# Later turning of the next expert's rows in the first wide MoE pass, with per-pass round tables

A Trainium2 kernel in raw Bass, reviewed for correctness before it was run.

## The reference

~~~python
import math
import jax, jax.numpy as jnp
from jax import lax
import numpy as np
D_MODEL = 1024
BATCH = 1
SEQ = 512
DEPTH = 2
CHUNK = 64
Q_BLOCK = 128
EPS = 1e-6
ROPE_THETA = 10000.0
CONV_DIM = D_MODEL
CONV_W = 3
SSD_HEADS = 16
SSD_HEAD_DIM = 64
SSD_DIM = SSD_HEADS * SSD_HEAD_DIM
SSD_GROUPS = 2
SSD_STATE = 64
SSD_CONV_W = 4
SSD_CONV_DIM = SSD_DIM + 2 * SSD_GROUPS * SSD_STATE
IN_EVEN = 3 * CONV_DIM + SSD_DIM + SSD_CONV_DIM + SSD_HEADS
MIX_EVEN = CONV_DIM + SSD_DIM
DIFF_HEADS = 8
DIFF_HEAD_DIM = 64
D_FF = 2816
N_EXPERTS = 8
TOP_K = 2
MOE_BLOCK = 128
N_EVEN = (DEPTH + 1) // 2
N_ODD = DEPTH // 2
kernel_name = "hybrid_conv_ssd_diffattn_moe_trunk"
def rmsnorm(x, g):
    xf = x.astype(jnp.float32)
    xf = xf * lax.rsqrt(jnp.mean(xf * xf, axis=-1, keepdims=True) + EPS)
    return (xf * g.astype(jnp.float32)).astype(x.dtype)
def causal_dwconv(x, w):
    k, c = w.shape
    return lax.conv_general_dilated(
        x, w.astype(x.dtype)[:, None, :], window_strides=(1,), padding=[(k - 1, 0)],
        dimension_numbers=("NWC", "WIO", "NWC"), feature_group_count=c)
def swiglu(x, w_gate, w_up, w_down):
    return (jax.nn.silu(x @ w_gate) * (x @ w_up)) @ w_down
def ssd_scan(x, dt, a, bm, cm):
    b, s, g, r, p = x.shape
    n = bm.shape[-1]
    nc = s // CHUNK
    x = x.reshape(b, nc, CHUNK, g, r, p)
    dt = dt.reshape(b, nc, CHUNK, g, r)
    bm = bm.reshape(b, nc, CHUNK, g, n)
    cm = cm.reshape(b, nc, CHUNK, g, n)
    xdt = x * dt[..., None]
    a_cs = jnp.cumsum(jnp.moveaxis(dt * a, 2, -1), axis=-1)
    idx = jnp.arange(CHUNK)
    tri = idx[:, None] >= idx[None, :]
    seg = a_cs[..., :, None] - a_cs[..., None, :]
    decay = jnp.exp(jnp.where(tri, seg, -jnp.inf))
    cb = jnp.einsum("bclgn,bcsgn->bcgls", cm, bm)
    y_diag = jnp.einsum("bcgrls,bcsgrp->bclgrp", cb[:, :, :, None] * decay, xdt)
    decay_states = jnp.exp(a_cs[..., -1:] - a_cs)
    xw = xdt * jnp.moveaxis(decay_states, -1, 2)[..., None]
    states = jnp.einsum("bclgn,bclgrp->bcgrpn", bm, xw)
    chunk_decay = jnp.exp(a_cs[..., -1])
    def step(h, inp):
        st, dec = inp
        return h * dec[..., None, None] + st, h
    h0 = jnp.zeros((b, g, r, p, n), x.dtype)
    _, prev = lax.scan(step, h0, (jnp.moveaxis(states, 1, 0), jnp.moveaxis(chunk_decay, 1, 0)))
    prev = jnp.moveaxis(prev, 0, 1)
    y_off = jnp.einsum("bclgn,bcgrpn->bclgrp", cm, prev) * jnp.moveaxis(jnp.exp(a_cs), -1, 2)[..., None]
    return (y_diag + y_off).reshape(b, s, g, r, p)
def conv_ssd_mixer(h, w_in, conv_w, ssd_conv_w, ssd_conv_b, dt_bias, a_log, d_skip, ssd_norm_g, w_out):
    b, s, _ = h.shape
    proj = h @ w_in
    cuts = np.cumsum([CONV_DIM, CONV_DIM, CONV_DIM, SSD_DIM, SSD_CONV_DIM]).tolist()
    bg, cg, hv, z, xbc, dt_raw = jnp.split(proj, cuts, axis=-1)
    y_a = bg * causal_dwconv(cg * hv, conv_w)
    xbc = jax.nn.silu(causal_dwconv(xbc, ssd_conv_w) + ssd_conv_b.astype(xbc.dtype))
    xs, bm, cm = jnp.split(xbc, [SSD_DIM, SSD_DIM + SSD_GROUPS * SSD_STATE], axis=-1)
    r = SSD_HEADS // SSD_GROUPS
    f32 = jnp.float32
    dt = jax.nn.softplus(dt_raw.astype(f32) + dt_bias.astype(f32))
    a = -jnp.exp(a_log.astype(f32))
    xs5 = xs.astype(f32).reshape(b, s, SSD_GROUPS, r, SSD_HEAD_DIM)
    y = ssd_scan(xs5, dt.reshape(b, s, SSD_GROUPS, r), a.reshape(SSD_GROUPS, r),
                 bm.astype(f32).reshape(b, s, SSD_GROUPS, SSD_STATE),
                 cm.astype(f32).reshape(b, s, SSD_GROUPS, SSD_STATE))
    y = y + d_skip.astype(f32).reshape(SSD_GROUPS, r)[:, :, None] * xs5
    y = y.reshape(b, s, SSD_DIM) * jax.nn.silu(z.astype(f32))
    yg = y.reshape(b, s, SSD_GROUPS, SSD_DIM // SSD_GROUPS)
    yg = yg * lax.rsqrt(jnp.mean(yg * yg, axis=-1, keepdims=True) + EPS)
    y_b = (yg.reshape(b, s, SSD_DIM) * ssd_norm_g.astype(f32)).astype(h.dtype)
    return jnp.concatenate([y_a, y_b], axis=-1) @ w_out
def rope_tables(seq):
    inv = 1.0 / (ROPE_THETA ** (jnp.arange(0, DIFF_HEAD_DIM, 2, dtype=jnp.float32) / DIFF_HEAD_DIM))
    ang = jnp.arange(seq, dtype=jnp.float32)[:, None] * inv[None, :]
    return jnp.cos(ang), jnp.sin(ang)
def apply_rope(x, cos, sin):
    xf = x.astype(jnp.float32)
    half = xf.shape[-1] // 2
    x1, x2 = xf[..., :half], xf[..., half:]
    c, s_ = cos[None, :, None, :], sin[None, :, None, :]
    return jnp.concatenate([x1 * c - x2 * s_, x2 * c + x1 * s_], axis=-1).astype(x.dtype)
def diff_attention(h, w_qkv, q_norm, k_norm, lam_q1, lam_k1, lam_q2, lam_k2, sub_norm, w_o, lambda_init, cos, sin):
    b, s, _ = h.shape
    q, k, v = jnp.split(h @ w_qkv, 3, axis=-1)
    q = apply_rope(rmsnorm(q.reshape(b, s, 2 * DIFF_HEADS, DIFF_HEAD_DIM), q_norm), cos, sin)
    k = apply_rope(rmsnorm(k.reshape(b, s, 2 * DIFF_HEADS, DIFF_HEAD_DIM), k_norm), cos, sin)
    v = v.reshape(b, s, DIFF_HEADS, 2 * DIFF_HEAD_DIM)
    q = jnp.transpose(q, (0, 2, 1, 3))
    k = jnp.transpose(k, (0, 2, 1, 3))
    v = jnp.transpose(v, (0, 2, 1, 3))
    f32 = jnp.float32
    lam = (jnp.exp(jnp.sum(lam_q1.astype(f32) * lam_k1.astype(f32)))
           - jnp.exp(jnp.sum(lam_q2.astype(f32) * lam_k2.astype(f32))) + lambda_init)
    scale = 1.0 / math.sqrt(DIFF_HEAD_DIM)
    outs = []
    for q0 in range(0, s, Q_BLOCK):
        q1 = q0 + Q_BLOCK
        qb, kb, vb = q[:, :, q0:q1], k[:, :, :q1], v[:, :, :q1]
        sc = jnp.einsum("bhqd,bhkd->bhqk", qb, kb).astype(f32) * scale
        qpos = jnp.arange(q0, q1)
        kpos = jnp.arange(q1)
        mask = (kpos[None, :] // CHUNK) <= (qpos[:, None] // CHUNK)
        p = jax.nn.softmax(jnp.where(mask, sc, -jnp.inf), axis=-1)
        p = p.reshape(b, DIFF_HEADS, 2, Q_BLOCK, q1)
        a = p[:, :, 0] - lam * p[:, :, 1]
        outs.append(jnp.einsum("bhqk,bhkd->bhqd", a.astype(v.dtype), vb))
    o = jnp.concatenate(outs, axis=2)
    o = rmsnorm(o, sub_norm) * (1.0 - lambda_init)
    o = jnp.transpose(o, (0, 2, 1, 3)).reshape(b, s, DIFF_HEADS * 2 * DIFF_HEAD_DIM)
    return o @ w_o
def moe_swiglu(h, w_router, w_gate_e, w_up_e, w_down_e):
    b, s, d = h.shape
    t = b * s
    xf = h.reshape(t, d)
    logits = (xf @ w_router).astype(jnp.float32)
    top_logit, top_idx = lax.top_k(logits, TOP_K)
    gates = jax.nn.softmax(top_logit, axis=-1)
    flat_e = top_idx.reshape(-1)
    flat_tok = jnp.repeat(jnp.arange(t, dtype=jnp.int32), TOP_K)
    flat_g = gates.reshape(-1)
    order = jnp.argsort(flat_e)
    se, st, sg = flat_e[order], flat_tok[order], flat_g[order]
    counts = jnp.bincount(flat_e, length=N_EXPERTS)
    starts = jnp.cumsum(counts) - counts
    padded = (counts + MOE_BLOCK - 1) // MOE_BLOCK * MOE_BLOCK
    pends = jnp.cumsum(padded)
    pstarts = pends - padded
    n_assign = t * TOP_K
    dest = pstarts[se] + (jnp.arange(n_assign) - starts[se])
    cap = n_assign + N_EXPERTS * MOE_BLOCK
    n_blocks = cap // MOE_BLOCK
    slot_tok = jnp.full((cap,), t, jnp.int32).at[dest].set(st)
    slot_gate = jnp.zeros((cap,), jnp.float32).at[dest].set(sg)
    block_e = jnp.minimum(jnp.searchsorted(pends, jnp.arange(n_blocks) * MOE_BLOCK, side="right"), N_EXPERTS - 1)
    xpad = jnp.concatenate([xf, jnp.zeros((1, d), xf.dtype)], axis=0)
    xb = xpad[slot_tok].reshape(n_blocks, MOE_BLOCK, d)
    def expert_block(args):
        xblk, e = args
        return swiglu(xblk, w_gate_e[e], w_up_e[e], w_down_e[e])
    yb = lax.map(expert_block, (xb, block_e)).reshape(cap, d)
    out = jnp.zeros((t + 1, d), jnp.float32).at[slot_tok].add(yb.astype(jnp.float32) * slot_gate[:, None])
    return out[:t].astype(h.dtype).reshape(b, s, d)
def setup_inputs(seed: int = 0) -> dict:
    key = jax.random.key(seed)
    ks = iter(jax.random.split(key, 48))
    f32 = jnp.float32
    def normal(shape, scale):
        return jax.random.normal(next(ks), shape, f32) * scale
    def gain(shape):
        return 1.0 + normal(shape, 0.02)
    D, F, E = D_MODEL, D_FF, N_EXPERTS
    dt0 = jnp.exp(jax.random.uniform(next(ks), (N_EVEN, SSD_HEADS), f32) * (math.log(0.1) - math.log(0.001)) + math.log(0.001))
    inp = {
        "x": normal((BATCH, SEQ, D), 1.0),
        "even_norm_mix": gain((N_EVEN, D)),
        "even_w_in": normal((N_EVEN, D, IN_EVEN), D ** -0.5),
        "even_conv_w": normal((N_EVEN, CONV_W, CONV_DIM), CONV_W ** -0.5),
        "ssd_conv_w": normal((N_EVEN, SSD_CONV_W, SSD_CONV_DIM), SSD_CONV_W ** -0.5),
        "ssd_conv_b": normal((N_EVEN, SSD_CONV_DIM), 0.02),
        "ssd_dt_bias": dt0 + jnp.log(-jnp.expm1(-dt0)),
        "ssd_a_log": jnp.log(jax.random.uniform(next(ks), (N_EVEN, SSD_HEADS), f32, 1.0, 16.0)),
        "ssd_d": gain((N_EVEN, SSD_HEADS)),
        "ssd_norm_g": gain((N_EVEN, SSD_DIM)),
        "even_w_out": normal((N_EVEN, MIX_EVEN, D), MIX_EVEN ** -0.5),
        "even_norm_ffn": gain((N_EVEN, D)),
        "ffn_w_gate": normal((N_EVEN, D, F), D ** -0.5),
        "ffn_w_up": normal((N_EVEN, D, F), D ** -0.5),
        "ffn_w_down": normal((N_EVEN, F, D), F ** -0.5),
        "odd_norm_mix": gain((N_ODD, D)),
        "attn_w_qkv": normal((N_ODD, D, 3 * D), D ** -0.5),
        "attn_q_norm": gain((N_ODD, DIFF_HEAD_DIM)),
        "attn_k_norm": gain((N_ODD, DIFF_HEAD_DIM)),
        "attn_lambda_q1": normal((N_ODD, DIFF_HEAD_DIM), 0.1),
        "attn_lambda_k1": normal((N_ODD, DIFF_HEAD_DIM), 0.1),
        "attn_lambda_q2": normal((N_ODD, DIFF_HEAD_DIM), 0.1),
        "attn_lambda_k2": normal((N_ODD, DIFF_HEAD_DIM), 0.1),
        "attn_sub_norm": gain((N_ODD, 2 * DIFF_HEAD_DIM)),
        "attn_w_o": normal((N_ODD, D, D), D ** -0.5),
        "odd_norm_ffn": gain((N_ODD, D)),
        "moe_w_router": normal((N_ODD, D, E), D ** -0.5),
        "moe_w_gate": normal((N_ODD, E, D, F), D ** -0.5),
        "moe_w_up": normal((N_ODD, E, D, F), D ** -0.5),
        "moe_w_down": normal((N_ODD, E, F, D), F ** -0.5),
    }
    return inp
def reference(x, even_norm_mix, even_w_in, even_conv_w, ssd_conv_w, ssd_conv_b, ssd_dt_bias, ssd_a_log,
              ssd_d, ssd_norm_g, even_w_out, even_norm_ffn, ffn_w_gate, ffn_w_up, ffn_w_down,
              odd_norm_mix, attn_w_qkv, attn_q_norm, attn_k_norm, attn_lambda_q1, attn_lambda_k1,
              attn_lambda_q2, attn_lambda_k2, attn_sub_norm, attn_w_o, odd_norm_ffn,
              moe_w_router, moe_w_gate, moe_w_up, moe_w_down):
    cos, sin = rope_tables(x.shape[1])
    for layer in range(DEPTH):
        i = layer // 2
        if layer % 2 == 0:
            h = rmsnorm(x, even_norm_mix[i])
            x = x + conv_ssd_mixer(h, even_w_in[i], even_conv_w[i], ssd_conv_w[i], ssd_conv_b[i],
                                   ssd_dt_bias[i], ssd_a_log[i], ssd_d[i], ssd_norm_g[i], even_w_out[i])
            h = rmsnorm(x, even_norm_ffn[i])
            x = x + swiglu(h, ffn_w_gate[i], ffn_w_up[i], ffn_w_down[i])
        else:
            lambda_init = 0.8 - 0.6 * math.exp(-0.3 * layer)
            h = rmsnorm(x, odd_norm_mix[i])
            x = x + diff_attention(h, attn_w_qkv[i], attn_q_norm[i], attn_k_norm[i], attn_lambda_q1[i],
                                   attn_lambda_k1[i], attn_lambda_q2[i], attn_lambda_k2[i], attn_sub_norm[i],
                                   attn_w_o[i], lambda_init, cos, sin)
            h = rmsnorm(x, odd_norm_ffn[i])
            x = x + moe_swiglu(h, moe_w_router[i], moe_w_gate[i], moe_w_up[i], moe_w_down[i])
    return x
_drawn_inputs = setup_inputs
def setup_inputs(seed=0):
    import zlib
    import numpy as np
    out = dict(_drawn_inputs(seed))
    spreads = {}
    factors = {'ssd_norm_g': 2.799,
     'even_norm_ffn': 2.736,
     'attn_q_norm': 3.157,
     'attn_k_norm': 4.298,
     'attn_lambda_q1': 3.038,
     'attn_lambda_k1': 3.929,
     'attn_lambda_k2': 3.842,
     'attn_sub_norm': 21.672,
     'odd_norm_ffn': 8.0}
    for name, (base, spread) in spreads.items():
        noise = np.random.default_rng([zlib.crc32(name.encode()), seed]).standard_normal(out[name].shape)
        drawn = base * np.exp(spread * noise) if base else spread * noise
        out[name] = __import__('jax').numpy.asarray(drawn.astype(out[name].dtype))
    for name, factor in factors.items():
        out[name] = (out[name] * factor).astype(out[name].dtype)
    return out
~~~

## The kernel before

This version passed the check below.

Parts that the change does not touch are left out, as marked.

~~~python
import math
import numpy as np
import concourse.bass as bass
from concourse import mybir
F32 = mybir.dt.float32
F32R = mybir.dt.float32r
BF16 = mybir.dt.bfloat16
I32 = mybir.dt.int32
U32 = mybir.dt.uint32
ALU = mybir.AluOpType
ACT = mybir.ActivationFunctionType
AX = mybir.AxisListType
P = 128
D = 1024
SEQ = 512
NT = SEQ // P
KD = D // P
EPS = 1e-6
LINE = 1024
INFO = 8
ROW = D + INFO
NO_TOKEN = 1024.0
SSD_HEADS, SSD_HD, SSD_N = 16, 64, 64
GROUP_HEADS = SSD_HEADS // 2
XBC_TILES = (D + 4 * SSD_N) // P
COL_CG, COL_HV, COL_Z, COL_XBC = D, 2 * D, 3 * D, 4 * D
COL_END = 4 * D + XBC_TILES * P + SSD_HEADS
HEADS, HD = 16, 64
PAIRS = HEADS // 2
SCALE = 1.0 / math.sqrt(HD)
LAMBDA_INIT = 0.8 - 0.6 * math.exp(-0.3)
MASKED = 1e30
FF = 2816
FT = FF // P
HALF_FT = FT // 2
HALF_UNITS = (HALF_FT + 1) // 2
E = 8
GROUP = 32
CAP = 160
FREE = 132
SMALL = 4
WIDE = E - SMALL
RESTS = WIDE + 1
RANK_WIDTHS = (CAP,) + (FREE,) * WIDE + (P,) * (SMALL - 1)
EXTRA = 7
MAXPASS = E + EXTRA
ROUNDS = FT // 2
WSLOTS = 4
S_CHUNKS = 6
S_RAW = 8
S_HL = 6
S_AHEAD = 5
S_UNITS = 3 * (FT // 4 * 4 + FT % 4)
S_LOADS = S_UNITS // 2
RAW_SLOTS = 4
HL_SLOTS = 4
AHEAD = 3
UNIT = KD * P
U_XBC = 0
U_DT = U_XBC + XBC_TILES
U_Z = U_DT + 1
U_A = U_Z + 8
U_OUT = U_A + 3 * KD
U_FF = U_OUT + 16
FF_HALF = 2 * HALF_FT + 2 * HALF_UNITS
U_QKV = U_FF + 2 * FF_HALF
U_WO = U_QKV + 24
N_UNITS = U_WO + 8
G_Z, G_OUT, G_DOWN, G_QKV, G_WO = 0, 2, (4, 5), 8, 15
HID_BANK = (4, 0)
TURN_BANK = (4, 4, 0, 4, 0)
FIRST_BANK = (0, 0, 4)
R_CONV, R_SCONV, R_SBIAS = 0, 3 * KD, 3 * KD + 4 * XBC_TILES
R_GAIN = R_SBIAS + XBC_TILES
R_FIRST = R_GAIN + KD
N_COLS = R_FIRST + KD
def build_trunk(nc, t, h_slots):
# ... lines 78 to 153 left out
    ps = nc.alloc_psum_tensor("ps", [P, 8, 512], F32)
# ... lines 155 to 159 left out
    def sem(name):
        sems[name] = nc.alloc_semaphore(name)
# ... lines 162 to 199 left out
    N = len(items)
    VALUE_STEP = 3
    O_STEP = 22
    TURN_O, SCORE = 1, 4
# ... lines 204 to 237 left out
    assert o <= NT * D * 4 + 24576
    gate_in, up_in, down_in = ([sem(f"{name}_in{s}") for s in range(WSLOTS)] for name in ("wg", "wu", "wd"))
    w_router, o = place("w_router", [P, KD, GROUP], F32, scratch + 57344)
    rt, o = place("rt", [P, 640], F32, o)
# ... lines 242 to 1601 left out
def build_experts(nc, out, h_slots, acc_evac, soft_end, x_sb, sem, place, ps, gain, gain_in, ident, ones, t_incl, stat,
# ... lines 1603 to 1633 left out
    s_lo = [place(f"s_lo{i}", [P, 1024], F32R, w_home[2 + i // 3] + 8192 * (i % 3) + 4096)[0] for i in range(S_HL)]
    s_silu, o_s = place("s_silu", [P, 2, 512], F32, 4 * NT * D * 4)
    s_hid, o_s = place("s_hid", [P, 2, 512], F32, o_s)
    xT_rest, o_s = place("xT_rest", [P, KD, CAP2], F32, o_s)
    assert o_s <= 4 * NT * D * 4 + 2 * KD * CAP * 4
    s_hid_hi, o_s = place("s_hid_hi", [P, 2, 512], F32R, o_hid)
    s_hid_lo, o_s = place("s_hid_lo", [P, 2, 512], F32R, o_s)
    s_x1_hi, o_s = place("s_x1_hi", [P, KD, P], F32R, o_s)
    rest_silu, o_s = place("rest_silu", [P, 2, P], F32, o_s)
    rest_hid, o_s = place("rest_hid", [P, P], F32, o_s)
    rest_hidT, o_s = place("rest_hidT", [P, 2, P], F32, o_s)
    assert o_s <= o_hid + (FT + 2) * CAP * 4
    s_x1_lo, _ = place("s_x1_lo", [P, KD, P], F32R, scratch + 65536 - D * 4)
    s_x0_hi, o_s = place("s_x0_hi", [P, KD, P], F32R, 8 * NT * D * 4)
    s_x0_lo, _ = place("s_x0_lo", [P, KD, P], F32R, o_s)
    s_x_hi, s_x_lo = (s_x0_hi, s_x1_hi), (s_x0_lo, s_x1_lo)
    def cut(lo, n):
        return rt[:, lo:lo + n]
    table_spare, logits, tops = cut(8, 4), cut(16, 32), cut(48, 32)
    chosen, onehot = cut(80, 8), cut(96, 64)
    sel, rank, cnt = cut(160, 32), cut(192, 32), cut(224, 8)
    more, end, first_more = cut(232, 8), cut(240, 8), cut(248, 8)
    slot_f, gate, iota_e, iota_w, ones8 = cut(256, 8), cut(264, 8), cut(272, 8), cut(280, 16), cut(296, 8)
    key, sorted_key = cut(304, 8), cut(312, 8)
    work, gdiff = cut(320, 64), cut(384, 12)
    pass_e, pos = cut(400, 8), cut(416, 8)
    width_e, base_e, delta_e, over = cut(424, 8), cut(432, 8), cut(440, 8), cut(600, 32)
    steps, first_e, back_no = cut(448, 128), cut(88, 8), cut(632, 8)
    swap, keep, top_g, mine = cut(576, 4), cut(580, 4), cut(584, 8), cut(592, 4)
    slot_i, extra_i = idx[:, 0:8], idx[:, 16:17]
    token_f, part_no, extra_no, lower = cut(396, 4), cut(596, 1), cut(597, 1), cut(598, 1)
    gate_diff, gate_exp, sel_made, ranked = sem("gate_diff"), sem("gate_exp"), sem("sel_made"), sem("ranked")
    routing, scattered = sem("routing"), sem("scattered")
    ORDER_MADE, PICK_MADE, EXTRAS_MADE, SLOTS_MADE = 1, 2, 3, 4
    rows_got, pool_step = sem("rows_got"), sem("pool_step")
    x_turned, x_copied, xT_made = sem("x_turned"), sem("x_copied"), sem("xT_made")
    tile_done, silu_done, hid_made = sem("tile_done"), sem("silu_done"), sem("hid_made")
    down_done, acc_read = sem("down_done"), sem("acc_read")
    y_turned, y_copied = sem("y_turned"), sem("y_copied")
    first_in, info_got = sem("first_in"), sem("info_got")
    out_begun, sums_got, sums_made, sums_stored = sem("out_begun"), sem("sums_got"), sem("sums_made"), sem("sums_stored")
    places_ready, picked = sem("places_ready"), sem("picked")
    xT_started = sem("xT_started")
    s_in = [sem(f"s_in{i}") for i in range(S_RAW)]
    s_high, s_low, s_used = sem("s_high"), sem("s_low"), sem("s_used")
    s_x_high, s_x_low = sem("s_x_high"), sem("s_x_low")
    s_silu_done, s_hid_made, s_hid_turned = sem("s_silu_done"), sem("s_hid_made"), sem("s_hid_turned")
    s_hid_high, s_hid_low = sem("s_hid_high"), sem("s_hid_low")
    s_y_copied, last_got, last_made = sem("s_y_copied"), sem("last_got"), sem("last_made")
    def rows_through(w):
        return 32 * min(w, RESTS) + 16 * max(0, w - RESTS)
    def infos_through(w):
        return 2 * min(w, RESTS) + max(0, w - RESTS)
    def sums_through(w):
        return 2 * min(w, RESTS) + max(0, min(w, E - 1) - RESTS)
    def small_x_turned(t):
        return 2 * WIDE + 1 + t + min(t, 1)
    def main_uses(s):
        return (WIDE * ROUNDS - s + WSLOTS - 1) // WSLOTS
    def extra_uses(s):
        return (ROUNDS - s + WSLOTS - 1) // WSLOTS
    def chunk_units(r):
        return 4 if r < S_CHUNKS - 1 else FT % 4
    def gate_unit(t, r):
        return t * S_UNITS + sum(2 * chunk_units(q) + (chunk_units(q - 1) if q else 0) for q in range(r))
    def up_unit(t, r):
        return gate_unit(t, r) + chunk_units(r)
    def down_unit(t, r):
        return up_unit(t, r + 1) + chunk_units(r + 1) if r + 1 < S_CHUNKS else (t + 1) * S_UNITS - chunk_units(r)
    def chunk_end(u):
        ends = [f(0, r) + chunk_units(r) for r in range(S_CHUNKS) for f in (gate_unit, up_unit, down_unit)]
        return min(e for e in ends if e > u)
    def chunk_banks(t, r):
        return (4, 5) if t == 0 or r % 2 == 0 else (2, 3)
    def turned_bank(t, r):
        return 6 if t == 0 else 6 + r % 2
    def same_banks(t, r):
        return (t == 0 and r > 0) or (t == 1 and r == 0)
    def wait_low(eng, u):
        eng.wait_ge(s_low, u + 1)
    def low_part(eng, u):
        eng.wait_ge(s_high, u + 1)
        return eng.tensor_tensor(s_lo[u % S_HL][:], s_raw[u // 2 % S_RAW][:, u % 2, :], s_hi[u % S_HL][:].bitcast(F32),
                                 ALU.subtract)
    def n_extra(eng):
        return eng.value_load(extra_i[0:1, :], min_val=0, max_val=EXTRA)
    @block.sync
    def _(sp):
        def load_rows(w):
            sp.dma_start(x_rows[:], h_slots[bass.ds(w * CAP, P), :]).then_inc(rows_got, 16)
            sp.dma_start(x_rows2[0:CAP2, :], h_slots[bass.ds(w * CAP + P, CAP2), :]).then_inc(rows_got, 16)
        def load_small_rows(w):
            sp.dma_start(x_rows[:], h_slots[w * CAP:w * CAP + P, :]).then_inc(rows_got, 16)
        def load_small(t):
            w = WIDE + t
            e = sp.value_load(pass_t[0:1, 0, w:w + 1], min_val=0, max_val=E - 1)
            w_gate, w_up, w_down = t_moe
            def load(u, src, n):
                q = u // 2
                if q in (0, 3):
                    sp.wait_ge(down_done, WIDE * ROUNDS - 3 + q // 3)
                if q == 6:
                    sp.wait_ge(out_begun, 16 * NT)
                if q >= S_RAW and 2 * (q - S_RAW) < S_UNITS:
                    sp.wait_ge(s_used, chunk_end(2 * (q - S_RAW)))
                elif q >= S_RAW:
                    wait_low(sp, 2 * (q - S_RAW) + 1)
                sp.dma_start(s_raw[q % S_RAW][:].rearrange("p a (b n) -> p (a b) n", n=n),
                             src.rearrange("(k p) n -> p k n", p=P)).then_inc(s_in[q % S_RAW], 16)
            for r in range(S_CHUNKS):
                c = slice(512 * r, min(512 * r + 512, FT * P))
                for u0, weight in ((gate_unit(t, r), w_gate), (up_unit(t, r), w_up)):
                    if r < S_CHUNKS - 1:
                        load(u0, weight[e, 0:D // 2, c], 512)
                        load(u0 + 2, weight[e, D // 2:D, c], 512)
                    else:
                        load(u0, weight[e, :, c], 256)
                for q in ((r - 1,) if 1 <= r < S_CHUNKS - 1 else (r - 1, r) if r else ()):
                    for i in range(0, chunk_units(q), 2):
                        b = 4 * q + i
                        load(down_unit(t, q) + i, w_down[e, b * P:(b + 2) * P, :], D)
                if r == 0 and t + 1 < SMALL:
                    sp.wait_ge(x_turned, small_x_turned(t))
                    sp.wait_ge(info_got, infos_through(w + 1))
                    load_small_rows(w + 1)
        sp.wait_ge(routing, ORDER_MADE)
        for w in range(WIDE):
            e = sp.value_load(pass_t[0:1, 0, w:w + 1], min_val=0, max_val=E - 1)
            for r in range(ROUNDS):
                u = w * ROUNDS + r
                if u >= WSLOTS:
                    sp.wait_ge(down_done, u - WSLOTS + 1)
                load_expert_round(sp, e, r, u % WSLOTS)
                if r == (WSLOTS if w else WSLOTS + 2):
                    if w == 0:
                        sp.wait_ge(scattered, 16 * 2 * NT)
                        sp.dma_start(first_info[:, 0, :], h_slots[0:P, D:ROW]).then_inc(first_in, 16)
                        sp.dma_start(first_info[0:CAP2, 1, :], h_slots[P:CAP, D:ROW]).then_inc(first_in, 16)
                    else:
                        sp.wait_ge(info_got, infos_through(w + 1))
                    sp.wait_ge(x_turned, w * 2 + 2)
                    load_rows(w + 1)
                if w == 1 and r < NT:
                    if r == 0:
                        sp.wait_ge(acc_evac, 48)
                    sp.dma_start(out_rows[r * P:(r + 1) * P, :], x_sb[:, r, :]).then_inc(out_begun, 16)
        for t in range(SMALL):
            load_small(t)
        sp.wait_ge(routing, EXTRAS_MADE)
        n = n_extra(sp)
        with sp.Fori(0, EXTRA) as x:
            with sp.If(x < n):
                e = sp.value_load(pass_t[0:1, 0, bass.ds(x + E, 1)], min_val=0, max_val=E - 1)
                sp.wait_ge(x_turned, x * 2 + (2 * RESTS + SMALL - 1))
                sp.wait_ge(info_got, x * 2 + infos_through(E))
                load_rows(x + E)
                sp.wait_ge(s_used, SMALL * S_UNITS)
                for r in range(ROUNDS):
                    sp.wait_ge(down_done, x * ROUNDS + (WIDE * ROUNDS + max(0, r - WSLOTS + 1)))
                    load_expert_round(sp, e, r, r % WSLOTS)
        sp.wait_ge(sums_stored, n * 32 + rows_through(E))
        sp.sem_inc(pool_step, 1)
    @block.tensor
    def _(pe):
        def keep_clock(n, bank):
            for _ in range(n):
                pe.matmul(ps[:, bank, :], ident[:], x_sb[:, 0, 0:512], start=True, stop=True)
        keep_clock(2, 1)
        pe.wait_ge(sel_made, 1)
        pe.matmul(ps[:, 7, 64:96], ones[:], sel, start=True, stop=True)
        pe.matmul(ps[:, 7, 0:32], t_incl[:], sel, start=True, stop=False, skip_group_check=True)
        for u in range(1, NT):
            mm = pe.matmul(ps[:, 7, 8 * u:32], ones[:], sel[:, 0:32 - 8 * u], start=False, stop=(u == NT - 1),
                           skip_group_check=True)
        mm.then_inc(ranked, 1)
        keep_clock(3, 0)
        pe.wait_ge(h_made, NT)
        pe.wait_ge(routing, PICK_MADE)
        for k in range(KD):
            for tt in range(NT):
                mm = pe.matmul(ps[:, k // 3, (k % 3) * CAP:(k % 3) * CAP + FREE], h_tok[:, tt, k * P:(k + 1) * P],
                               pick[:, tt, 0:FREE], start=(k % 3 == 0 and tt == 0), stop=(tt == NT - 1),
                               skip_group_check=True)
# ... lines 1817 to 1820 left out
            for k in range(KD):
                mm = pe.transpose(ps[:, 6 + k // 4, (k % 4) * P:(k % 4 + 1) * P], x_rows[:, k * P:(k + 1) * P],
                                  ident[:])
            mm.then_inc(x_turned, 1)
        def turn_x_rest(bank=6):
            for k in range(KD):
                mm = pe.transpose(ps[:, bank, k * CAP2:(k + 1) * CAP2], x_rows2[0:CAP2, k * P:(k + 1) * P],
                                  ident[0:CAP2, 0:CAP2])
            mm.then_inc(x_turned, 1)
        def turn_y(lo, n, bank=6):
            for k in range(KD):
                mm = pe.transpose(ps[0:n, bank + k // 4, (k % 4) * P:(k % 4 + 1) * P], yT[:, k, lo:lo + n], ident[:])
            mm.then_inc(y_turned, 1)
        def hidden_tile(f, bank, s, width, first=False):
            c = (f % 2) * P
            for i in range(2):
                for k in range(KD):
                    if first and i == 0 and k == 6:
                        pe.wait_ge(xT_made, 1)
                    mm = pe.matmul(ps[:, bank, i * CAP:i * CAP + width], w_slots[s][i][:, k, c:c + P],
                                   xT[:, k, 0:width], start=(k == 0), stop=(k == KD - 1))
            mm.then_inc(tile_done, 1)
        def down(r, s, width):
            for f in (2 * r, 2 * r + 1):
                for d in range(KD):
                    mm = pe.matmul(ps[:, d // 3, (d % 3) * CAP:(d % 3) * CAP + width],
                                   w_slots[s][2][:, f % 2, d * P:(d + 1) * P], hid[:, f, 0:width],
                                   start=(f == 0 and d % 3 == 0), stop=(f == FT - 1), skip_group_check=True)
            mm.then_inc(down_done, 1)
        def main_pass(w, width):
            def hidden(f):
                u, g = w * ROUNDS + f // 2, w * FT + f
                s = u % WSLOTS
                if f % 2 == 0:
                    pe.wait_ge(gate_in[s], 16 * (u // WSLOTS + 1))
                    pe.wait_ge(up_in[s], 16 * (u // WSLOTS + 1))
                if g >= 3:
                    pe.wait_ge(hid_made, g - 2)
                hidden_tile(f, 3 + g % 3, s, width, g == 0)
            def down_round(r):
                u = w * ROUNDS + r
                pe.wait_ge(hid_made, w * FT + 2 * r + 2)
                pe.wait_ge(down_in[u % WSLOTS], 16 * (u // WSLOTS + 1))
                down(r, u % WSLOTS, width)
            if w:
                pe.wait_ge(xT_made, w + 1)
            else:
                pe.wait_ge(xT_started, 2)
            for r in range(ROUNDS):
                if r == 8:
                    if w + 1 < WIDE:
                        pe.wait_ge(x_copied, w * 2 + 3)
                    else:
                        pe.wait_ge(s_x_low, 2)
                hidden(2 * r)
                hidden(2 * r + 1)
                if r == 1 and w >= 1:
                    pe.wait_ge(acc_read, w)
                    pe.wait_ge(x_copied, w * 2 + 2)
                    turn_y(0, P)
                if r == 2 and w >= 1:
                    pe.wait_ge(y_copied, w * 2 - 1)
                    turn_y(P, CAP2)
                if r == 6:
                    if w >= 1:
                        pe.wait_ge(y_copied, w * 2)
                    pe.wait_ge(rows_got, 32 * (w + 1))
                    turn_x_main()
                if r == 8:
                    turn_x_rest()
                if r >= 1:
                    down_round(r - 1)
            down_round(ROUNDS - 1)
        def small_pass(t):
            xh, xl = s_x_hi[t % 2], s_x_lo[t % 2]
            def products(out, sh, sl, u, cut, first, last):
                wh, wl = s_hi[u % S_HL][:, cut], s_lo[u % S_HL][:, cut]
                pe.matmul(out, sh, wh, start=first, stop=False, skip_group_check=True)
                pe.matmul(out, sh, wl, start=False, stop=False, skip_group_check=True)
                return pe.matmul(out, sl, wh, start=False, stop=last, skip_group_check=True)
            def rest_hidden(u0, r, half):
                n = 512 if r < S_CHUNKS - 1 else 256
                for i in range(chunk_units(r)):
                    for j in range(1024 // n):
                        k = 1024 // n * i + j
                        for c in range(n // P):
                            mm = pe.matmul(ps[GROUP * c:GROUP * c + GROUP, (3, 7)[half], 0:P], xT_rest[:, k, :],
                                           s_raw[(u0 + i) // 2 % S_RAW][:, i % 2, n * j + P * c:n * j + P * c + P],
                                           start=(k == 0), stop=(k == KD - 1), skip_group_check=True)
                return mm
            def rest_down(u0, r):
                for f in range(chunk_units(r)):
                    for c in range(4):
                        mm = pe.matmul(ps[GROUP * c:GROUP * c + GROUP, 2, 0:256],
                                       rest_hidT[:, r % 2, GROUP * f:GROUP * f + GROUP],
                                       s_raw[(u0 + f) // 2 % S_RAW][:, f % 2, 256 * c:256 * c + 256],
                                       start=(r == 0 and f == 0), stop=(4 * r + f == FT - 1), skip_group_check=True)
                return mm
            def hidden_cols(u0, r, bank, half, then=None):
                n = 512 if r < S_CHUNKS - 1 else 256
                per = 1024 // n
                for i in range(chunk_units(r)):
                    wait_low(pe, u0 + i)
                    for j in range(per):
                        k = per * i + j
                        mm = products(ps[:, bank, 0:n], xh[:, k, :], xl[:, k, :], u0 + i, slice(n * j, n * j + n),
                                      k == 0, k == KD - 1)
                    if t == 0 and i == chunk_units(r) - 1:
                        mm = rest_hidden(u0, r, half)
                    mm.then_inc(s_used, 1)
                    if then and i == (chunk_units(r) - 1 if t == 0 else min(2, chunk_units(r) - 1)):
                        then()
            def turn_hidden(r):
                g = t * S_CHUNKS + r
                pe.wait_ge(s_hid_made, g + 1)
                if g >= 2:
                    pe.wait_ge(s_hid_low, g - 1)
                if r == 2 or r == 3:
# ... lines 1939 to 2003 left out
        def extra_pass(x):
# ... lines 2005 to 2010 left out
            for r in range(ROUNDS):
                s = r % WSLOTS
                there = x * (16 * extra_uses(s)) + 16 * (main_uses(s) + r // WSLOTS + 1)
                pe.wait_ge(gate_in[s], there)
                pe.wait_ge(up_in[s], there)
# ... lines 2016 to 2031 left out
    def _(act):
# ... lines 2033 to 2119 left out
                                     ACT.Copy)
            ins.then_inc(y_copied, 1)
            act.wait_ge(y_copied, 2 * WIDE + 1)
            act.activation(y_rows2[0:CAP2, :], y_rows2[0:CAP2, :], ACT.Copy, scale=rest_info[0:CAP2, WIDE % 3, 1:2]
                           ).then_inc(y_copied, 1)
        def small_y_copy(t, dst):
            w = WIDE + t
            act.wait_ge(s_used, (t + 1) * S_UNITS)
            act.wait_ge(info_got, infos_through(w + 1))
            if w < E - 1:
                act.wait_ge(sums_made, sums_through(w))
            for h in range(2):
                act.activation(dst[:, 512 * h:512 * h + 512], ps[:, h, :], ACT.Copy,
                               scale=pass_info[:, w % 3, 1:2]).then_inc(s_y_copied, 1)
        for w in range(WIDE):
            for f in range(FT):
                g = w * FT + f
                act.wait_ge(tile_done, g + 1)
                if g >= 2:
                    act.wait_ge(hid_made, g - 1)
                gate_act(f, 3 + g % 3)
                if f == 4 and w >= 1:
                    copy_wide_main(w - 1)
                if f == 6 and w >= 1:
                    copy_wide_rest(w - 1)
                if f == 14 and w + 1 == WIDE:
                    small_x_high(0)
        for t in range(SMALL):
            small_pass(t)
        small_y_copy(SMALL - 1, last_rows)
        act.wait_ge(routing, EXTRAS_MADE)
        n = n_extra(act)
        with act.Fori(0, EXTRA) as x:
            with act.If(x < n):
                for f in range(FT):
                    act.wait_ge(tile_done, x * FT + (WIDE * FT + f + 1))
                    act.wait_ge(hid_made, x * FT + (WIDE * FT + f - 1))
                    gate_act(f, 3 + f % 3)
                act.wait_ge(y_turned, x * 2 + (2 * WIDE + 1))
                act.wait_ge(info_got, x * 2 + (infos_through(E) + 2))
                act.wait_ge(sums_made, x * 2 + sums_through(E))
                copy_y(y_rows, P, pass_info[:, 3, 1:2])
                act.wait_ge(y_turned, x * 2 + (2 * WIDE + 2))
                copy_y(y_rows2, CAP2, rest_info[:, 3, 1:2], 3)
    @block.gpsimd
    def _(pool):
        pool.iota(place_no[:], [[1, CAP]], base=1, channel_multiplier=0, allow_small_or_imprecise_dtypes=True)
        pool.drain().then_inc(places_ready, 1)
        pool.wait_ge(routing, SLOTS_MADE)
        pool.wait_ge(tile_done, 5)
        for j in range(2 * NT):
            pool.indirect_dma_start(h_slots, bass.IndirectOffsetOnAxis(ap=slot_i[:, j:j + 1], axis=0),
                                    h_tok[:, j % NT, :], None).then_inc(scattered, 16)
        def token_of(rows, i, n):
            return bass.IndirectOffsetOnAxis(ap=rows[0:n, i, 0:1].bitcast(I32), axis=0)
        def fetch(sums, rows, i, n):
            pool.indirect_dma_start(sums[0:n, :], None, out_rows, token_of(rows, i, n), bounds_check=SEQ - 1,
                                    oob_is_err=False).then_inc(sums_got, 16)
        def send(sums, rows, i, n):
            pool.indirect_dma_start(out_rows, token_of(rows, i, n), sums[0:n, :], None, bounds_check=SEQ - 1,
                                    oob_is_err=False).then_inc(sums_stored, 16)
        def add(sums, got, n):
            pool.tensor_tensor(sums[0:n, :], sums[0:n, :], got[0:n, :], ALU.add).then_inc(sums_made, 1)
        pool.wait_ge(out_begun, 16 * NT)
        for w in range(E - 1):
            pool.wait_ge(info_got, infos_through(w + 1))
            if w:
                pool.wait_ge(sums_stored, rows_through(w))
            fetch(sum_rows, pass_info, w % 3, P)
            if w < RESTS:
                fetch(sum_rows2, rest_info, w % 3, CAP2)
            pool.wait_ge(sums_got, rows_through(w + 1))
            if w < WIDE:
                pool.wait_ge(y_copied, 2 * w + 1)
                add(sum_rows, y_rows, P)
                pool.wait_ge(y_copied, 2 * w + 2)
                add(sum_rows2, y_rows2, CAP2)
                pool.wait_ge(sums_made, 2 * w + 2)
            else:
                pool.wait_ge(s_y_copied, 2 * (w - WIDE + 1))
                add(sum_rows, y_rows, P)
                if w < RESTS:
                    pool.wait_ge(y_copied, 2 * RESTS)
                    add(sum_rows2, y_rows2, CAP2)
                pool.wait_ge(sums_made, sums_through(w + 1))
            send(sum_rows, pass_info, w % 3, P)
            if w < RESTS:
                send(sum_rows2, rest_info, w % 3, CAP2)
        pool.wait_ge(routing, EXTRAS_MADE)
        n = n_extra(pool)
        with pool.Fori(0, EXTRA) as x:
            with pool.If(x < n):
                pool.wait_ge(info_got, x * 2 + (infos_through(E) + 2))
                pool.wait_ge(sums_stored, x * 32 + rows_through(E - 1))
                pool.sem_inc(pool_step, 1)
                fetch(sum_rows, pass_info, 3, P)
                fetch(sum_rows2, rest_info, 3, CAP2)
                pool.wait_ge(sums_got, x * 32 + (rows_through(E - 1) + 32))
                pool.wait_ge(y_copied, x * 2 + (2 * RESTS + 2))
# ... lines 2219 to 2231 left out
    def _(dve):
# ... lines 2233 to 2403 left out
        def small_pass(t):
            def hidden_low(r):
                g = t * S_CHUNKS + r
                n = chunk_units(r) * P
                dve.wait_ge(s_hid_high, g + 1)
                dve.tensor_tensor(s_hid_lo[:, r % 2, 0:n], ps[:, turned_bank(t, r), 0:n], s_hid_hi[:, r % 2, 0:n].bitcast(F32),
                                  ALU.subtract).then_inc(s_hid_low, 1)
            for r in range(S_CHUNKS):
                g = t * S_CHUNKS + r
                n = 512 if r < S_CHUNKS - 1 else 256
                if t == 0 and r == 0:
                    low_parts(2)
                    dve.wait_ge(down_done, WIDE * ROUNDS)
                    copy_acc()
                low_parts(up_unit(t, r) - 1 + S_AHEAD)
                if r >= 1:
                    hidden_low(r - 1)
                low_parts(up_unit(t, r) + chunk_units(r) - 1 + S_AHEAD)
                dve.wait_ge(s_used, up_unit(t, r) + chunk_units(r))
                dve.wait_ge(s_silu_done, g + 1)
                if g >= 2:
                    dve.wait_ge(s_hid_turned, g - 1)
                if t == 0:
                    m = GROUP * chunk_units(r)
                    dve.tensor_tensor(rest_hid[0:m, :], ps[0:m, 7, 0:P], rest_silu[0:m, r % 2, :], ALU.mult)
                dve.tensor_tensor(s_hid[:, r % 2, 0:n], ps[:, chunk_banks(t, r)[1], 0:n], s_silu[:, r % 2, 0:n], ALU.mult
                                  ).then_inc(s_hid_made, 1)
                if r == 2 and 0 < t < SMALL - 1:
                    small_x_low(t + 1)
                    main_info(WIDE + t + 1)
                if r == S_CHUNKS - 1:
                    low_parts(down_unit(t, r - 1) + S_AHEAD)
                    hidden_low(r)
                if r >= 1:
                    low_parts(down_unit(t, r - 1) + chunk_units(r - 1) - 1 + S_AHEAD)
                if t == 0 and r == 2:
                    small_x_low(1)
                    main_info(WIDE + 1)
        def add_last_rows():
            dve.wait_ge(last_got, 16)
            for h in range(2):
                dve.wait_ge(s_y_copied, 2 * (SMALL - 1) + h + 1)
                c = slice(512 * h, 512 * h + 512)
                dve.tensor_tensor(last_sums[:, c], last_rows[:, c], last_sums[:, c], ALU.add).then_inc(last_made, 1)
        for w in range(WIDE):
            for f in range(FT):
                g = w * FT + f
                dve.wait_ge(silu_done, g + 1)
                weigh_up(f, 3 + g % 3)
                if f == 14 and w + 1 < WIDE:
                    dve.wait_ge(x_turned, w * 2 + 3)
                    copy_x_main(xT_next)
                    if w == 0:
                        dve.wait_ge(first_in, 32)
                        read_info(pass_info, 0, first_info[:, 0, :], P, 0)
                        read_info(rest_info, 0, first_info[:, 1, :], CAP2, P)
                    main_info(w + 1)
                if f == 14 and w + 1 == WIDE:
                    small_x_low(0)
                    main_info(WIDE)
                if f == 18:
                    dve.wait_ge(x_turned, w * 2 + 4)
                    if w + 1 < WIDE:
                        copy_x_rest(xT_next).then_inc(x_copied, 1)
                    else:
                        dve.tensor_copy(xT_rest[:], ps[:, 6, 0:KD * CAP2].rearrange("p (a b) -> p a b", a=KD)
                                        ).then_inc(x_copied, 1)
                    rest_of_info(w + 1)
            if w + 1 < WIDE:
                dve.drain()
                dve.tensor_copy(xT[:], xT_next[:]).then_inc(xT_made, 1)
                dve.wait_ge(down_done, (w + 1) * ROUNDS)
                copy_acc()
        for t in range(SMALL):
            small_pass(t)
        n = n_extra(dve)
        with dve.Fori(0, EXTRA) as x:
            with dve.If(x < n):
                dve.wait_ge(x_turned, x * 2 + (2 * RESTS + SMALL))
                copy_x_main(xT)
                dve.wait_ge(x_turned, x * 2 + (2 * RESTS + SMALL + 1))
                copy_x_rest(xT, 3).then_inc(x_copied, 1)
                dve.drain().then_inc(xT_made, 1)
                dve.wait_ge(sums_stored, x * 32 + rows_through(E - 1))
                read_info(pass_info, 3, x_rows[:, D:ROW], P, extra_no)
                dve.tensor_scalar(extra_no, extra_no, -float(P), None, ALU.add)
                dve.drain()
                read_info(rest_info, 3, x_rows2[:, D:ROW], CAP2, extra_no)
                dve.tensor_scalar(extra_no, extra_no, -float(CAP2), None, ALU.add)
                dve.drain()
                for f in range(FT):
                    dve.wait_ge(silu_done, x * FT + (WIDE * FT + f + 1))
                    weigh_up(f, 3 + f % 3)
                dve.wait_ge(down_done, x * ROUNDS + (WIDE + 1) * ROUNDS)
                copy_acc()
        add_last_rows()
    block.__exit__(None, None, None)
INPUTS = ["x", "even_norm_mix", "even_w_in", "even_conv_w", "ssd_conv_w", "ssd_conv_b", "ssd_dt_bias", "ssd_a_log",
          "ssd_d", "ssd_norm_g", "even_w_out", "even_norm_ffn", "ffn_w_gate", "ffn_w_up", "ffn_w_down",
          "odd_norm_mix", "attn_w_qkv", "attn_q_norm", "attn_k_norm", "attn_lambda_q1", "attn_lambda_k1",
          "attn_lambda_q2", "attn_lambda_k2", "attn_sub_norm", "attn_w_o", "odd_norm_ffn",
          "moe_w_router", "moe_w_gate", "moe_w_up", "moe_w_down"]
def build(nc, t, out):
    h_slots = nc.dram_tensor("h_slots", (MAXPASS * CAP, ROW), F32, kind="Internal").ap()
    build_experts(nc, out, h_slots, **build_trunk(nc, t, h_slots))
def rope_table():
    inv = (1.0 / (10000.0 ** (np.arange(0, HD, 2, dtype=np.float32) / HD))).astype(np.float32)
    ang = np.arange(SEQ, dtype=np.float32)[:, None] * inv[None, :]
    return np.stack([np.cos(ang), np.sin(ang)], axis=1).astype(np.float32)
def columns(inputs):
# ... lines 2514 to 2516 left out
def kernel(**inputs):
# ... lines 2518 to 2521 left out
    for name in INPUTS:
        a = np.ascontiguousarray(inputs[name])
        arrays[f"in_{name}"] = a
        t[name] = nc.dram_tensor(f"in_{name}", a.shape, mybir.dt.from_np(a.dtype), kind="ExternalInput").ap()
# ... lines 2526 to 2528 left out
    for name in ("x_features", "columns"):
        t[name] = nc.dram_tensor(f"in_{name}", arrays[f"in_{name}"].shape, F32, kind="ExternalInput").ap()
    t["rope"] = nc.dram_tensor("in_rope", (SEQ, 2, HD // 2), F32, kind="ExternalInput").ap()
    out = nc.dram_tensor("out_x", (1, SEQ, D), F32, kind="ExternalOutput").ap()
# ... lines 2533 to 2535 left out
~~~

## The change

In the first wide expert pass, the rows of the next expert can be fetched only after the token scatter has finished, and that scatter competes with the early weight loads. The change starts the scatter later (after nine hidden tiles instead of five) and moves the row fetch and the transposes of the first pass to later rounds, so the tensor engine does not stall on them. Two tables, `X_TURN` and `X_REST`, give the round of the main and rest transposes for each pass. In pass 0 the SP, tensor and vector streams all take their positions from these tables, and passes 1 to 3 keep their old rounds.

~~~diff
--- before.py
+++ after.py
@@ -1679,8 +1679,9 @@
     s_x_high, s_x_low = sem("s_x_high"), sem("s_x_low")
     s_silu_done, s_hid_made, s_hid_turned = sem("s_silu_done"), sem("s_hid_made"), sem("s_hid_turned")
     s_hid_high, s_hid_low = sem("s_hid_high"), sem("s_hid_low")
     s_y_copied, last_got, last_made = sem("s_y_copied"), sem("last_got"), sem("last_made")
+    X_TURN, X_REST = (8, 6, 6, 6), (9, 8, 8, 8)
     def rows_through(w):
         return 32 * min(w, RESTS) + 16 * max(0, w - RESTS)
     def infos_through(w):
         return 2 * min(w, RESTS) + max(0, w - RESTS)
@@ -1763,9 +1764,9 @@
                 u = w * ROUNDS + r
                 if u >= WSLOTS:
                     sp.wait_ge(down_done, u - WSLOTS + 1)
                 load_expert_round(sp, e, r, u % WSLOTS)
-                if r == (WSLOTS if w else WSLOTS + 2):
+                if r == (WSLOTS if w else X_TURN[0]):
                     if w == 0:
                         sp.wait_ge(scattered, 16 * 2 * NT)
                         sp.dma_start(first_info[:, 0, :], h_slots[0:P, D:ROW]).then_inc(first_in, 16)
                         sp.dma_start(first_info[0:CAP2, 1, :], h_slots[P:CAP, D:ROW]).then_inc(first_in, 16)
@@ -1866,9 +1867,9 @@
                 pe.wait_ge(xT_made, w + 1)
             else:
                 pe.wait_ge(xT_started, 2)
             for r in range(ROUNDS):
-                if r == 8:
+                if r == X_REST[w]:
                     if w + 1 < WIDE:
                         pe.wait_ge(x_copied, w * 2 + 3)
                     else:
                         pe.wait_ge(s_x_low, 2)
@@ -1880,14 +1881,14 @@
                     turn_y(0, P)
                 if r == 2 and w >= 1:
                     pe.wait_ge(y_copied, w * 2 - 1)
                     turn_y(P, CAP2)
-                if r == 6:
+                if r == X_TURN[w]:
                     if w >= 1:
                         pe.wait_ge(y_copied, w * 2)
                     pe.wait_ge(rows_got, 32 * (w + 1))
                     turn_x_main()
-                if r == 8:
+                if r == X_REST[w]:
                     turn_x_rest()
                 if r >= 1:
                     down_round(r - 1)
             down_round(ROUNDS - 1)
@@ -2165,9 +2166,9 @@
     def _(pool):
         pool.iota(place_no[:], [[1, CAP]], base=1, channel_multiplier=0, allow_small_or_imprecise_dtypes=True)
         pool.drain().then_inc(places_ready, 1)
         pool.wait_ge(routing, SLOTS_MADE)
-        pool.wait_ge(tile_done, 5)
+        pool.wait_ge(tile_done, 9)
         for j in range(2 * NT):
             pool.indirect_dma_start(h_slots, bass.IndirectOffsetOnAxis(ap=slot_i[:, j:j + 1], axis=0),
                                     h_tok[:, j % NT, :], None).then_inc(scattered, 16)
         def token_of(rows, i, n):
@@ -2449,9 +2450,9 @@
             for f in range(FT):
                 g = w * FT + f
                 dve.wait_ge(silu_done, g + 1)
                 weigh_up(f, 3 + g % 3)
-                if f == 14 and w + 1 < WIDE:
+                if f == 2 * X_TURN[w] + 2 and w + 1 < WIDE:
                     dve.wait_ge(x_turned, w * 2 + 3)
                     copy_x_main(xT_next)
                     if w == 0:
                         dve.wait_ge(first_in, 32)
@@ -2460,9 +2461,9 @@
                     main_info(w + 1)
                 if f == 14 and w + 1 == WIDE:
                     small_x_low(0)
                     main_info(WIDE)
-                if f == 18:
+                if f == 2 * X_REST[w] + 2:
                     dve.wait_ge(x_turned, w * 2 + 4)
                     if w + 1 < WIDE:
                         copy_x_rest(xT_next).then_inc(x_copied, 1)
                     else:
~~~

## The check

The check is the build for the chip, then a run in the instruction-level simulator with its race detector on. The run must end, and the outputs must be finite and agree with the reference within bounds. The ways it can end:

A. it passes
B. a data race: two accesses to the same memory (SBUF, PSUM or DRAM) that nothing orders, a PSUM bank conflict among them
C. a semaphore race: a wait that different increments can meet, or an increment or clear that is not ordered with a wait and can change what the wait sees
D. deadlock or hang: instructions wait on each other for ever, whether the build finds the cycle, the simulator stops, or the run times out
E. NaN or inf turns up in an output or on the way
F. wrong values: finite, but they differ from the reference by more than the check allows
G. a read of memory that was never written or still holds another tile's data, or an access out of bounds
H. the build refuses the kernel: no space, an operand or instruction that the hardware rules do not allow, or a check of the builder such as low-precision accumulation
I. the chip stops the program with an error

## The review, before the run

The constants are ROUNDS = 11, FT = 22, WIDE = 4, WSLOTS = 4. For w = 1..3 the tables give 6 and 8. The DVE positions become 2·6+2 = 14 and 2·8+2 = 18, as before, so only w = 0 changes.

**SP, w = 0.** Round 8 is u = 8 and waits `down_done` ≥ 5. PE has finished down rounds 0..6 before its own wait on `rows_got` in round 8. The SP then waits `scattered` 128 and `x_turned` ≥ 2, both independent of that PE wait. Weights for u = 8 are issued before `load_rows(1)`, so `hidden(16)` and `hidden(17)` can run. Safe.

**Pool.** `tile_done` ≥ 9 is met by `hidden(8)` in round 4. The scatter needs nothing from later rounds. Safe.

**Banks 6 and 7.** `turn_x_main` fills both, `copy_x_main` reads them, and `turn_x_rest` overwrites bank 6. What orders the last two is `pe.wait_ge(x_copied, w * 2 + 3)`, which is 3 for w = 0. The visible counts fit a start value of 2: `turn_y` at w = 1 waits for 4, after one main and one rest copy. The increment to 3 must come from the DVE block that begins with `copy_x_main(xT_next)`. The visible ACT loop copies no x rows in pass 0.

**Position of that wait against that copy.** On PE the wait stands at the head of the round, before `hidden(2 * r)`. On DVE the copy stands after `dve.wait_ge(silu_done, g + 1)` and `weigh_up(f, ...)` of tile f = 2·X_TURN + 2.

- Before: the copy is at f = 14. Tile 14 belongs to round 7, and the PE wait is at round 8. Tile 14 is issued before PE blocks, so DVE reaches the copy.
- After, w = 0: the copy is at f = 2·8+2 = 18. Tile 18 is `hidden(18)`, the first tile of round 9. X_REST[0] = 9 puts the PE wait at the head of round 9, ahead of `hidden(18)`.

Tracing w = 0:

1. PE finishes `hidden(16)`, `hidden(17)`, `turn_x_main` (`x_turned` = 3) and `down_round(7)`. `tile_done` is 18 and `down_done` becomes 8.
2. PE enters r = 9 and waits `x_copied` ≥ 3.
3. ACT finishes f = 17 and waits `tile_done` ≥ 19, which only `hidden(18)` gives.
4. DVE finishes `weigh_up(17)` and waits `silu_done` ≥ 19, which ACT cannot give. The copy sits behind this wait.

PE waits for DVE, DVE for ACT and ACT for PE. SP cannot break the cycle. It loads u = 9, 10 and 11, then stops at u = 12, which needs `down_done` ≥ 9. Pool is held at `out_begun`.

The old tables had a gap of two rounds between main and rest turns, and the DVE formula (+2 tiles) relies on that gap. Here the gap is one. The rest copy at f = 20 would have been well placed: `turn_x_rest` comes in round 9, and tile 20 belongs to round 10.

**Races.** The wait that protects bank 6 is still present, so nothing overwrites it early. Every visible `h_slots` load still follows `scattered` on SP or a later wait. No new semaphore increments are added and totals per pass are unchanged.

**Shapes, bounds, numerics.** The tables have four entries for w in 0..3. No arithmetic, address or dtype changes. f = 18 and f = 20 both lie below 22, so neither DVE block is skipped.

Least trust: `if r == X_REST[w]:` before `hidden(2 * r)`, against `if f == 2 * X_TURN[w] + 2 and w + 1 < WIDE:` on DVE. The remaining doubt is the hidden body of `copy_x_main` and the start value of `x_copied`. If 3 were already reached without this copy, the old kernel would have had nothing ordering `turn_x_rest` after the copy: `hidden(17)` waits only `hid_made` ≥ 15, which is `weigh_up(14)`, just before the copy.

Chances: A 4%, B 2%, C 1%, D 91%, E 0.5%, F 0.5%, G 0.5%, H 0.5%, I 0%.

Forecast: D.

## The result

The version deadlocked.

~~~text
DeadlockException: Deadlock detected!
simulate(): machine quiescent with 10 timeline(s) still parked — deadlock:
  core 0 I-10931: parked on SemWait { wait: SyncWait { sync_type: semaphore, id: 216, ant_name: Some("x_copied"), wait_mode: sem_ge_imm, wait_value: Some(3), wait_reg: None }, receive_overhead_ns: 12 }
  core 0 I-16403: parked on SemWait { wait: SyncWait { sync_type: semaphore, id: 218, ant_name: Some("tile_done"), wait_mode: sem_ge_imm, wait_value: Some(19), wait_reg: None }, receive_overhead_ns: 4 }
  core 0 I-17789: parked on SemWait { wait: SyncWait { sync_type: semaphore, id: 227, ant_name: Some("out_begun"), wait_mode: sem_ge_imm, wait_value: Some(64), wait_reg: None }, receive_overhead_ns: 8 }
  core 0 I-18156: parked on SemWait { wait: SyncWait { sync_type: semaphore, id: 219, ant_name: Some("silu_done"), wait_mode: sem_ge_imm, wait_value: Some(19), wait_reg: None }, receive_overhead_ns: 7 }
  core 0 I-18158: parked on DeviceAcquire { device: Engine { engine: DVE, component: WAIT_STAGE }, role: OTHER, parts: DeviceParts { mask: 65535, mode: 0 } }
  core 0 I-18159: parked on DeviceAcquire { device: Engine { engine: DVE, component: WAIT_STAGE }, role: OTHER, parts: DeviceParts { mask: 65535, mode: 0 } }
  core 0 I-18161: parked on DeviceAcquire { device: Engine { engine: DVE, component: WAIT_STAGE }, role: OTHER, parts: DeviceParts { mask: 65535, mode: 0 } }
  core 0 I-18162: parked on DeviceAcquire { device: Engine { engine: DVE, component: WAIT_STAGE }, role: OTHER, parts: DeviceParts { mask: 65535, mode: 0 } }
  core 0 I-18163: parked on DeviceAcquire { device: Engine { engine: DVE, component: WAIT_STAGE }, role: OTHER, parts: DeviceParts { mask: 65535, mode: 0 } }
  core 0 I-19296: parked on SemWait { wait: SyncWait { sync_type: semaphore, id: 221, ant_name: Some("down_done"), wait_mode: sem_ge_imm, wait_value: Some(9), wait_reg: None }, receive_overhead_ns: 0 }
  Core 0: PE waits for DVE, DVE waits for ACT, ACT waits for PE.
  The program has branches, so an instruction said to be still to come may never run.
  Core 0: PE is stuck at I-10931 (EventSemaphore, just before kernel.py:1841): x_copied (Sem216) is 2 and must be >= 3. DVE I-18159 (TensorCopy, kernel.py:2384) would add 1, but comes 2 instructions after I-18156, where DVE is stuck; 8 more instructions would add to it.
  Core 0: DVE is stuck at I-18156 (TensorTensor, kernel.py:2380): silu_done (Sem219) is 18 and must be >= 19. ACT I-16404 (Activation, kernel.py:2042) would add 1, but comes 1 instruction after I-16403, where ACT is stuck; 91 more instructions would add to it.
[cut]
~~~

## The repair

A later version passed the same check. Against the failing version:

~~~diff
--- before.py
+++ after.py
@@ -1674,19 +1674,19 @@
     out_begun, sums_got, sums_made, sums_stored = sem("out_begun"), sem("sums_got"), sem("sums_made"), sem("sums_stored")
     places_ready, picked = sem("places_ready"), sem("picked")
     xT_started = sem("xT_started")
     s_in = [sem(f"s_in{i}") for i in range(S_RAW)]
     s_high, s_low, s_used = sem("s_high"), sem("s_low"), sem("s_used")
     s_x_high, s_x_low = sem("s_x_high"), sem("s_x_low")
     s_silu_done, s_hid_made, s_hid_turned = sem("s_silu_done"), sem("s_hid_made"), sem("s_hid_turned")
     s_hid_high, s_hid_low = sem("s_hid_high"), sem("s_hid_low")
     s_y_copied, last_got, last_made = sem("s_y_copied"), sem("last_got"), sem("last_made")
-    X_TURN, X_REST = (8, 6, 6, 6), (9, 8, 8, 8)
+    X_TURN, X_REST = (7, 6, 6, 6), (9, 8, 8, 8)
     def rows_through(w):
         return 32 * min(w, RESTS) + 16 * max(0, w - RESTS)
     def infos_through(w):
         return 2 * min(w, RESTS) + max(0, w - RESTS)
     def sums_through(w):
         return 2 * min(w, RESTS) + max(0, min(w, E - 1) - RESTS)
     def small_x_turned(t):
         return 2 * WIDE + 1 + t + min(t, 1)
     def main_uses(s):
@@ -1759,19 +1759,19 @@
                     load_small_rows(w + 1)
         sp.wait_ge(routing, ORDER_MADE)
         for w in range(WIDE):
             e = sp.value_load(pass_t[0:1, 0, w:w + 1], min_val=0, max_val=E - 1)
             for r in range(ROUNDS):
                 u = w * ROUNDS + r
                 if u >= WSLOTS:
                     sp.wait_ge(down_done, u - WSLOTS + 1)
                 load_expert_round(sp, e, r, u % WSLOTS)
-                if r == (WSLOTS if w else X_TURN[0]):
+                if r == (WSLOTS if w else 2 * WSLOTS):
                     if w == 0:
                         sp.wait_ge(scattered, 16 * 2 * NT)
                         sp.dma_start(first_info[:, 0, :], h_slots[0:P, D:ROW]).then_inc(first_in, 16)
                         sp.dma_start(first_info[0:CAP2, 1, :], h_slots[P:CAP, D:ROW]).then_inc(first_in, 16)
                     else:
                         sp.wait_ge(info_got, infos_through(w + 1))
                     sp.wait_ge(x_turned, w * 2 + 2)
                     load_rows(w + 1)
                 if w == 1 and r < NT:
~~~

## Which parts matter

Each of these was run through the same check:

- only the part of the repair at lines 1683 to 1683 (from `X_TURN, X_REST = (8, 6, 6, 6), (9, 8, 8, 8)`) of the failing version: passed the check
- only the part of the repair at lines 1768 to 1768 (from `if r == (WSLOTS if w else X_TURN[0]):`) of the failing version: deadlocked, as before

## Why

**The fault.** The change sets `X_TURN, X_REST = (8, 6, 6, 6), (9, 8, 8, 8)`. For pass 0 this puts the main turn in round 8 and the rest turn in round 9, one round apart. Two other lines need at least two rounds between them.

On the tensor engine, `if r == X_REST[w]:` leads to `pe.wait_ge(x_copied, w * 2 + 3)`, and that wait stands before `hidden(2 * r)`. In pass 0 it asks for 3 at the head of round 9, ahead of tile 18.

On the vector engine, the main copy stands under `if f == 2 * X_TURN[w] + 2 and w + 1 < WIDE:`, which gives f = 18. It comes after `dve.wait_ge(silu_done, g + 1)` and `weigh_up(f, 3 + g % 3)` of that same f. On the scalar engine, the work of f = 18 stands after `act.wait_ge(tile_done, g + 1)`, which asks for 19.

**Order of events.**

1. The tensor engine finishes round 8: tiles 16 and 17, `turn_x_main()` and `down_round(7)`. `tile_done` is 18 and `down_done` is 8.
2. At round 9 it waits for `x_copied` ≥ 3 while the value is 2. The tool names a spot just before kernel.py:1841. Counted from the printed lines, that is the matmul in `hidden_tile`.
3. The scalar engine waits for `tile_done` ≥ 19, which only tile 18 would give.
4. The vector engine waits for `silu_done` ≥ 19, which the scalar engine would give. The copy that would raise `x_copied` comes later in its stream. The tool places that TensorCopy 2 instructions after the stuck one.

So the tensor engine waits for the vector engine, the vector engine for the scalar engine, and the scalar engine for the tensor engine.

The other two waits are consequences. SP wants `down_done` ≥ 9, which is `u - WSLOTS + 1` at u = 12. Pool wants `out_begun` ≥ 64, whose stores SP issues during pass 1.

In passes 0 to 2, where `w + 1 < WIDE`, the copy's tile, 2·X_TURN + 2, must be issued before the head of round X_REST. That requires X_REST ≥ X_TURN + 2. The old positions 6 and 8 met it exactly.

**The repair.** `X_TURN, X_REST = (7, 6, 6, 6), (9, 8, 8, 8)` moves the copy to f = 16. Tile 16 is the first tile of round 8, so it is issued before the wait at round 9. This is a cure: the wait that keeps `turn_x_rest` off bank 6 until it has been copied stays in place, and the cycle no longer exists. This part alone passed.

The SP edit, `if r == (WSLOTS if w else 2 * WSLOTS):`, does not cure the deadlock. In the failing version `X_TURN[0]` is 8 and `2 * WSLOTS` is 8, so alone it changes nothing, and it deadlocked as before. Together with the table edit it keeps the row fetch after round 8's weights, where `X_TURN[0]` would now put it at round 7.

`pool.wait_ge(tile_done, 9)` has no part in the fault. The repair leaves it unchanged.

Raising `X_REST[0]` to 10 instead would put the rest copy at f = 22, outside `range(FT)` (not run).

**Not settled.** The code behind the first two counts of `x_copied` is left out. The tool shows only that the value was 2. No timing is shown for any version.

## On a chip

It would hang on a chip too, since the cycle lies in the kernel's own waits, which no timing can satisfy. The Trainium skill's page "Debugging Trainium Hangs" lists an unsatisfiable set of semaphore waits as a cause of kernel hangs; no chip run is shown.

## The review in hindsight

The review chose D and named the cause. The deciding step was placing both sides in code order: "Tile 18 is `hidden(18)`, the first tile of round 9. X_REST[0] = 9 puts the PE wait at the head of round 9, ahead of `hidden(18)`." Its numbers match the tool's message: `x_copied` short of 3, `tile_done` 19, `silu_done` 19, SP at `down_done` 9 and Pool at `out_begun`.

It also saw that "the DVE formula (+2 tiles) relies on that gap", which is the condition the table edit of the repair restores.

The body of `copy_x_main` was left out, so the review inferred that this copy raises `x_copied` to 3. It argued that bank 6 would otherwise have been unprotected in the old kernel. The tool's message bears out the inference about the count: the value was 2, and the TensorCopy that would add 1 lay just behind the stuck vector instruction. No real flaw is found in the review.

## What to carry to other kernels

When round numbers become tunable tables, write down the distances that the fixed numbers satisfied and check every new entry against them. Here one engine's wait at the head of a round needed a copy that another engine performs after the first tile of the round that follows the main turn, so the two entries had to differ by at least two. For each wait that was moved, or whose raising instruction was moved, find the instruction that raises the semaphore, list the waits standing before it in its own stream, and make sure none of them needs, directly or through a third engine, work that the waiter issues later.
